# A change to a kernel

A Trainium2 kernel in raw Bass. Each change is traced through the code before it is run; then its result is given, and at the end why.

## The inputs

From the reference program:

~~~python
D_MODEL = 1024
BATCH = 1
SEQ = 256
DEPTH = 2
HEAD_DIM = 64
N_SB = 6
N_DSA = 6
N_IDX = 8
IDX_DIM = 64
TOPK_MAX = 256
N_HG = 4
HG_DK = 128
HG_DV = 64
D_FF = 4 * D_MODEL
ROPE_THETA = 500000.0
ROT_DIM = HEAD_DIM // 4
Q_BLOCK = 128
HG_CHUNK = 64
EPS = 1e-6
F_MIN = 1e-12
NEG = -1e30
W_SB = N_SB * HEAD_DIM
W_DSA = N_DSA * HEAD_DIM
W_HF = N_HG * HG_DK
W_HV = N_HG * HG_DV
IDX_SCALE = (IDX_DIM * N_IDX) ** -0.5
SPLITS = (W_SB, W_SB, W_SB,
          W_DSA, HEAD_DIM, HEAD_DIM,
          N_IDX * IDX_DIM, IDX_DIM, N_IDX,
          W_HF, W_HF, W_HV, W_HV,
          D_MODEL, D_MODEL, D_MODEL)
D_IN = sum(SPLITS)
N_MIXERS = 2
N_HY_LAYERS = (DEPTH + 1) // 2
N_AT_LAYERS = DEPTH // 2
D_MIX = D_MODEL
MEM_LEN = 256
MEM_HEADS = 4
D_MEM = MEM_HEADS * HEAD_DIM
D_MAIN = D_MIX - D_MEM
N_Q_HEADS = D_MAIN // HEAD_DIM
N_KV_HEADS = 4
GQA_GROUP = N_Q_HEADS // N_KV_HEADS
GRID_W = 64
ROPE_THETA_2 = 10000.0
ROPE_AXIS_DIM = HEAD_DIM // 2
HY_ORDER = 2
HY_SHORT = 3
def setup_inputs(seed=0):
    out = dict(first_inputs(seed))
    for name, value in second_inputs(seed + 1).items():
        if name != "x":
            out[name + "_2"] = value
    return out
def setup_inputs(seed=0):
    import zlib
    import numpy as np
    out = dict(_drawn_inputs(seed))
    spreads = {}
    factors = {'qn_dsa': 8.0,
     'kn_dsa': 8.0,
     'hgrn_lb': 3.936,
     'hgrn_onorm': 5.246,
     'ffn_norm_g_2': 3.47,
     'mem_norm_g_2': 8.0,
     'final_norm_g_2': 2.868,
     'hy_filt_b1_2': 5.543,
     'hy_filt_b2_2': 7.032,
     'hy_filt_freq_2': 8.0,
     'at_q_norm_g_2': 8.0,
     'at_k_norm_g_2': 8.0}
    for name, (base, spread) in spreads.items():
        noise = np.random.default_rng([zlib.crc32(name.encode()), seed]).standard_normal(out[name].shape)
        drawn = base * np.exp(spread * noise) if base else spread * noise
        out[name] = __import__('jax').numpy.asarray(drawn.astype(out[name].dtype))
    for name, factor in factors.items():
        out[name] = (out[name] * factor).astype(out[name].dtype)
    return out
~~~

## The kernel

This version passes the check below. Parts that the changes do not touch are left out, as marked.

~~~python
import math
from contextlib import ExitStack, contextmanager
import numpy as np
import concourse.bass as bass
from concourse import mybir
F32 = mybir.dt.float32
I32 = mybir.dt.int32
ALU = mybir.AluOpType
ACT = mybir.ActivationFunctionType
AX = mybir.AxisListType.X
P = 128
T = 256
NT = T // P
D = 1024
ND = D // P
DEPTH = 2
HD = 64
# ... lines 18 to 25 left out
ROT = HD // 4
# ... lines 27 to 38 left out
D_MAIN = 768
NM = D_MAIN // P
N_QH, N_KV, N_MEM = 12, 4, 4
N_EXP = 16
# ... lines 43 to 46 left out
ORD = 2
NC2 = ORD * D_MAIN
SLOTS = 6
MORE = 6
SLOT = 3072
TINY = -3.0e38
class Counter:
    def __init__(self, prog, name, start=0):
        self.prog, self.name, self.count = prog, name, start
        self.sem = prog.nc.alloc_semaphore(name)
        prog.counters.append(self)
    def mark(self):
        return Mark(self, self.count, self.prog.loop)
class Mark:
    def __init__(self, counter, count, loop):
        self.counter, self.count, self.loop = counter, count, loop
# ... lines 63 to 75 left out
        self.prog, self.eng, self.name = prog, eng, name
        self.sig = Counter(prog, "s_" + name)
# ... lines 78 to 91 left out
    def done(self, inst, counter=None):
        s = counter or self.sig
        inst.then_inc(s.sem, 1)
        s.count += 1
        return s.mark()
# ... lines 97 to 99 left out
class Program:
    def __init__(self, nc, per_iteration):
# ... lines 102 to 107 left out
        self.sp = Engine(self, nc.sync, "sp")
        self.engines = (self.pe, self.act, self.dve, self.pool)
        self.used = Counter(self, "used", SLOTS)
        nc.tensor.sem_inc(self.used.sem, SLOTS)
        self.landed = [Counter(self, f"landed{i}") for i in range(SLOTS + MORE)]
        self.ring = nc.alloc_sbuf_tensor("ring", [P, SLOTS, SLOT], F32)
# ... lines 114 to 118 left out
    def meet(self):
        marks = [e.sig.mark() for e in self.engines] + [self.used.mark()]
        for e in self.engines:
            e(*[m for m in marks if m.count])
        self.free_marks = [[] for _ in range(4)]
# ... lines 124 to 142 left out
    def dma(self, engine, name, pairs, *after):
        s = Counter(self, f"in_{name}")
        engine(*after)
        for to, of in pairs:
            engine.eng.dma_start(to, of).then_inc(s.sem, 16)
            s.count += 16
        return s.mark()
    def unit(self, src, rows, cols):
        slot = self.order.pop(0)
        self.order.append(slot)
        ring, at = slot
# ... lines 154 to 161 left out
    def grow(self, more):
        self.pe.eng.sem_inc(self.used.sem, MORE)
        self.used.count += MORE
        self.order += [(more, i) for i in range(MORE)]
# ... lines 166 to 168 left out
    def take(self):
        i = self.free_order.pop(0)
        self.pe(*self.free_marks[i])
        return i, self.psum[:, i, :, :]
    def give(self, i, *marks):
        self.free_marks[i] = list(marks)
        self.free_order.append(i)
class Kernel:
    def __init__(self, nc, per_iteration, ins, consts, out, probe=None):
        self.nc, self.ins, self.c, self.out = nc, ins, consts, out
        self.prog = Program(nc, per_iteration)
        p = self.prog
        self.PE, self.A, self.V, self.G = p.pe, p.act, p.dve, p.pool
        self.probes = probe
        self.room, self.names, self.fillers = ExitStack(), {}, []
    def probe(self, name, ap, *after):
        if self.probes is not None:
            o = self.nc.dram_tensor("dbg_" + name, tuple(ap.shape), F32, kind="ExternalOutput").ap()
            self.probes.append("dbg_" + name)
            m = self.prog.dma(self.G, "dbg_" + name, [(o, ap)], *after)
            self.G(m)
    def sb(self, name, shape, dt=F32):
        self.names[name] = self.names.get(name, 0) + 1
        name += f"_{self.names[name]}" if self.names[name] > 1 else ""
        return self.room.enter_context(self.nc.sbuf_tensor(name, shape, dt))
# ... lines 194 to 205 stand in the diff
        m = V.done(V.eng.tensor_scalar(out, ss, 1.0 / n, EPS, ALU.mult, ALU.add))
        A(m)
        m = A.done(A.eng.activation(out, out, ACT.Sqrt))
        V(m)
        return V.done(V.eng.reciprocal(out, out))
# ... lines 211 to 213 left out
    def normed_rows(self, x, xn, *after):
        V, A = self.V, self.A
        self.sqrt_table()
        V(*after)
        for tt in range(NT):
            A(*after[tt:tt + 1])
            m = A.done(A.eng.activation(xn[:, tt, :], x[:, tt, :], ACT.Square,
                                        accum_out=self.ss[:, tt:tt + 1]))
        m = self.rstd(self.ss[:, 0:NT], D, self.rs[:, 0:NT], m)
        A(m)
        V(m)
        for tt in range(NT):
            rs = self.rs[:, tt:tt + 1]
            mv = V.done(V.eng.tensor_scalar(xn[:, tt, 0:D // 2], x[:, tt, 0:D // 2], rs, None, ALU.mult))
            ma = A.done(A.eng.activation(xn[:, tt, D // 2:], x[:, tt, D // 2:], ACT.Copy, scale=rs))
        return mv, ma
    def turned(self, xn, xT, gain, *after):
        PE, A, V, p = self.PE, self.A, self.V, self.prog
# ... lines 232 to 255 left out
        for _ in range(n):
# ... lines 257 to 262 left out
    def project_T(self, src, xT, cols, evacuate):
        PE, p = self.PE, self.prog
        u = self.unit(src, ND, cols)
        n = cols // P
        i, ps = p.take()
        for c in range(n):
            o = ps[:, c // 2, (c % 2) * T:(c % 2) * T + T]
            for d in range(ND):
                if d == ND // 2:
                    PE(*self.xT_late)
                last = PE.eng.matmul(o, u[:, d, c * P:(c + 1) * P], xT[:, d, :],
                                     start=d == 0, stop=d == ND - 1)
        m = PE.done(last, p.used)
        flat = ps.rearrange("p a (b t) -> p (a b) t", t=T)[:, 0:n, :]
        p.give(i, *evacuate(n, flat, m))
    def project(self, src, xT, cols, evacuate):
        PE, p = self.PE, self.prog
        u = self.unit(src, ND, cols)
        i, ps = p.take()
# ... lines 282 to 289 left out
    def copy_to(self, dst, engine=None, scale=None):
        at = [0]
        def evacuate(n, ps, m):
            o = dst[:, at[0]:at[0] + n, :]
            at[0] += n
            return [self.copy(o, ps, m, engine, scale)]
        return evacuate
    def copy(self, o, i, m, engine=None, scale=None):
        engine = engine or self.A
        engine(m)
        if engine is self.A:
            r = engine.done(engine.eng.activation(o, i, ACT.Copy, scale=1.0 if scale is None else scale))
        elif scale is None:
            r = engine.done(engine.eng.tensor_copy(o, i))
        else:
            r = engine.done(engine.eng.tensor_scalar(o, i, scale, None, ALU.mult))
        self.m_copy = r
        return r
    def accumulate(self, srcs, lhsT, x, ready):
        PE, V, p = self.PE, self.V, self.prog
        PE(*ready(0))
        i, pa = p.take()
        j, pb = p.take()
        pair = (pa, pb)
        for n, (src, at, rows) in enumerate(srcs):
            PE(*(ready(n) if n else ()))
            u = self.unit(src, rows, D)
            end = n == len(srcs) - 1
            steps = [(r, tt) for r in range(rows) for tt in range(NT)]
            if end:
                steps.sort(key=lambda s: s[1])
            for r, tt in steps:
                for h in range(2):
                    last = PE.eng.matmul(pair[tt][:, h, :], lhsT[:, at + r, tt * P:(tt + 1) * P],
                                         u[:, r, h * 512:(h + 1) * 512],
                                         start=n == 0 and r == 0, stop=end and r == rows - 1)
                if end and (r, tt) == (rows - 1, 0):
                    m0 = PE.done(last)
            m1 = PE.done(last, p.used)
        marks = []
        for tt, m in ((0, m0), (1, m1)):
            V(m)
            marks.append(V.done(V.eng.tensor_tensor(x[:, tt, :], x[:, tt, :],
                                                    pair[tt].rearrange("p a b -> p (a b)"), ALU.add)))
        p.give(i, marks[0])
        p.give(j, marks[1])
        return marks
    def row_panels(self, w, n, first=0):
        out, at = [], first
        while at < n:
            r = min(3, n - at)
            out.append((w[at * P:(at + r) * P, :], at, r))
            at += r
        return out
    def setup(self):
        p, c, ins, sb = self.prog, self.c, self.ins, self.sb
        PE, A, V, G = self.PE, self.A, self.V, self.G
        self.ident = sb("ident", [P, P])
        self.x = sb("x", [P, NT, D])
        self.xT = sb("xT", [P, ND, T])
        self.xn = sb("xn", [P, NT, D])
# ... lines 351 to 354 left out
        m_x = p.dma(A, "x", [(self.x[:, :, :], ins["x"][0].rearrange("(a p) d -> p a d", p=P))])
        self.m_ident = p.dma(A, "ident", [(self.ident[:, :], c["ident"])])
        rows, at = [], 0
        self.col = {}
        for name in ("norm_mix", "norm_mlp", "hgrn_lb", "mix_norm_g_2", "ffn_norm_g_2", "mem_norm_g_2"):
            a = ins[name]
            n = math.prod(a.shape) // P
            flat = a.rearrange("a (b p) -> (a b) p", p=P) if len(a.shape) == 2 else a.rearrange("(b p) -> b p", p=P)
            rows.append((at, n, flat))
# ... lines 364 to 370 stand in the diff
        m = p.dma(p.sp, "rows", pairs)
        PE(m, self.m_ident)
        i, ps = p.take()
        PE.eng.transpose(ps[:, 0, 0:at], rowbuf[0:at, 0, :], self.ident[0:at, 0:at])
        m = PE.done(PE.eng.transpose(ps[:, 0, P:P + n_short], rowbuf[0:n_short, 1, :],
                                     self.ident[0:n_short, 0:n_short]))
        V(m)
        V.done(V.eng.tensor_copy(self.par[:, 0, 0:at], ps[:, 0, 0:at]))
        m_par = V.done(V.eng.tensor_copy(self.par[:, 1, 0:n_short], ps[:, 0, P:P + n_short]))
        p.give(i, m_par)
        self.m_par = m_par
        self.m_x = m_x
    def gains(self, name, l=0):
        at = self.col[name] + l * ND
        return self.par[:, 0, at:at + ND]
    def block1_memory(self):
        sb, p, c, A, G = self.sb, self.prog, self.c, self.A, self.G
        self.gate = sb("gate", [P, 4 * ND, T])
        self.mixT = sb("mixT", [P, ND, T])
# ... lines 390 to 397 left out
        self.work = sb("work", [P, NT, T])
        self.top8 = sb("top8", [P, NT, 8])
# ... lines 400 to 409 left out
        self.ones = sb("ones", [P, T])
# ... lines 411 to 420 left out
        V = self.V
# ... lines 422 to 432 left out
        at = self.col["hgrn_lb"]
# ... lines 434 to 454 left out
    def layer_vectors(self, l):
        p, V, G, ins = self.prog, self.V, self.G, self.ins
# ... lines 457 to 467 left out
    def held_back(self, t, *marks):
        G = self.G
# ... lines 470 to 472 left out
        PE, A, V, p = self.PE, self.A, self.V, self.prog
        PE(self.m_sqk)
        i, ps = p.take()
# ... lines 476 to 489 left out
        V.done(V.eng.scalar_tensor_tensor(out=e, in0=z, scalar=0.0, in1=e, op0=ALU.max, op1=ALU.add))
# ... lines 491 to 496 left out
    def sb_weights(self, c):
        PE, A, G = self.PE, self.A, self.G
        i, ps, e, m = self.sb_state[c]
# ... lines 500 to 516 left out
        PE, p = self.PE, self.prog
        e, m = self.sb_state[c]
        PE(m, self.m_sv)
        i, ps = p.take()
# ... lines 521 to 533 left out
    def branch(self, k, w, nrow, oT, after):
        PE, V, G, p = self.PE, self.V, self.G, self.prog
# ... lines 536 to 560 left out
    def dsa_rows(self):
        V, G = self.V, self.G
# ... lines 563 to 602 left out
    def dsa_turn(self):
        PE, p, d = self.PE, self.prog, self.dsa
# ... lines 605 to 613 left out
        for g in range(0, 9, 4):
# ... lines 615 to 621 left out
            flat = ps.rearrange("p a (b t) -> p (a b) t", t=T)
# ... lines 623 to 632 left out
    def dsa_index(self, tt):
        PE, A, V, G, p = self.PE, self.A, self.V, self.G, self.prog
# ... lines 635 to 637 left out
        hs = 4 if tt else 8
# ... lines 639 to 667 left out
    def dsa_select(self):
        V = self.V
# ... lines 670 to 674 left out
        for r in range(K_TOP // 8):
            src = self.score if r == 0 else self.work
            for tt in range(NT):
                if r:
                    V.eng.wait_ge(step, n_step - 1)
                V.eng.max(out=self.top8[:, tt, :], in_=src[:, tt, 0:(tt + 1) * P]).then_inc(step, 1)
# ... lines 681 to 697 left out
    def dsa_attend(self, tt):
        PE, A, V, p = self.PE, self.A, self.V, self.prog
# ... lines 700 to 702 left out
        slots = [0, 2, 1, 3, 4, 5] if tt else [0, 2, 4, 1, 3, 5]
# ... lines 704 to 735 left out
        for kt in range(tt + 1):
# ... lines 737 to 746 left out
        i, ps = p.take()
# ... lines 748 to 761 left out
        A, V = self.A, self.V
# ... lines 763 to 776 left out
    def hg_level(self, m_, w, free):
        A, V = self.A, self.V
        def halves(t):
# ... lines 780 to 794 left out
        PE, V, p = self.PE, self.V, self.prog
# ... lines 796 to 817 left out
    def hg_small(self):
        PE, V, p = self.PE, self.V, self.prog
        part = self.gatebuf
# ... lines 821 to 866 left out
        PE, A, V, p = self.PE, self.A, self.V, self.prog
        self.fill()
        PE(self.m_att, self.m_hvg)
        i, ps = p.take()
# ... lines 871 to 893 left out
        i, ps = p.take()
# ... lines 895 to 901 left out
    def mlp(self, l, ds):
        A, V, G, p, ins = self.A, self.V, self.G, self.prog, self.ins
        xn = self.normed_rows(self.x, self.xn, *self.m_xs)
        ready = self.turned(self.xn, self.xT, self.gcur[:, ND:], *xn)
        self.PE(*ready)
        hid, at = self.gate, [0]
        self.hid_marks = []
        def evacuate(n, ps, m):
            o = hid[:, at[0]:at[0] + n, :]
            at[0] += n
# ... lines 912 to 914 left out
            self.hid_marks.append(V.done(V.eng.tensor_tensor(o, o, o, ALU.mult)))
            return [m]
        w = ins["w_up"][ds(l, 1), :, :].rearrange("a d n -> (a d) n")
        for c in range(0, D_FF, 384):
            n = min(384, D_FF - c)
            self.project_T(w[:, c:c + n], self.xT, n, evacuate)
        w = ins["w_down"][ds(l, 1), :, :].rearrange("a d n -> (a d) n")
        self.m_xs = self.accumulate(self.row_panels(w, D_FF // P), hid, self.x,
                                    lambda n: [self.hid_marks[n]])
        self.sqrt_table()
    def block1(self):
        p, ins, A, V, PE = self.prog, self.ins, self.A, self.V, self.PE
        self.block1_memory()
# ... lines 928 to 934 stand in the diff
        self.topk_step = p.nc.alloc_semaphore("topk_step")
        with p.loop_of("layers", DEPTH) as l:
            self.sb_state, self.sb_free = {}, [None, None]
            self.hw_free = [None, None]
            self.m_sc = [None] * NT
            self.m_rel = self.m_lg = self.m_pt = None
            self.m_mix = {}
            xn = self.normed_rows(self.x, self.xn)
# ... lines 943 to 945 left out
            ready = self.turned(self.xn, self.xT, self.gcur[:, 0:ND], *xn)
            PE(*ready)
            w = ins["w_in"][ds(l, 1), :, :].rearrange("a d n -> (a d) n")
            xT = self.xT
            self.project_T(w[:, C_SQ:C_SQ + 384], xT, 384, self.copy_to(self.sqT, scale=HD ** -0.5))
            self.project_T(w[:, C_SK:C_SK + 384], xT, 384, self.copy_to(self.skT))
            self.m_sqk = self.m_copy
            def evac(dst):
                def f(ps, m):
                    self.m_ev = self.copy(dst, ps, m)
                    return [self.m_ev]
                return f
            self.project(w[:, C_SV:C_SV + 384], xT, 384, evac(self.sv[:, :, :]))
# ... lines 959 to 973 left out
            at = [0]
# ... lines 975 to 1020 left out
            self.fillers[4:4] = [
                lambda: self.project(w[:, C_HI:C_HI + 256], xT, 256, evac(self.hvg[:, :, 0:256])),
                lambda: self.project(w[:, C_HI + 256:C_HI + 512], xT, 256, silu_hg)]
# ... lines 1024 to 1034 left out
            b_hg = self.branch(2, br["w_br_hgrn"], 2, self.hg_oT, lambda: [m_hg])
            next(b_hg)
            next(b_hg)
            self.m_xs = self.accumulate(self.row_panels(br["w_out"], ND), self.mixT, self.x,
                                        lambda n: [self.m_mix[4 if n else 0]])
            self.mlp(l, ds)
# ... lines 1041 to 1052 stand in the diff
        pairs = [(self.router[:, i], ins["router_w_2"][i].rearrange("(c p) e -> p c e", p=P)) for i in range(DEPTH)]
        self.m_c2 = p.dma(G, "consts2", pairs + [(self.iota[:, :], c["iota"])])
        self.att_free = [None, None]
    def memory_units(self):
# ... lines 1057 to 1065 stand in the diff
        out, last_job = [], None
        for n, job in enumerate(jobs + [None]):
            k, was = n % 2, (n - 1) % 2
            if job:
                tt, qT, kT, v, oT = job
                i, ps = p.take()
# ... lines 1072 to 1081 left out
            if last_job:
# ... lines 1083 to 1086 left out
                for kt in range(NT):
# ... lines 1088 to 1092 left out
                mv = self.copy(pt[:, 1].rearrange("p h q -> p (h q)"), pt_ps[:, 1, :], m, V)
# ... lines 1094 to 1104 left out
            if last_job:
                PE(ma, mv)
                j, o_ps = p.take()
                for h in range(4):
                    o = slice((h % 2) * HD, (h % 2 + 1) * HD)
                    q = (h % 2) * 2 + h // 2
                    for kt in range(NT):
                        last = PE.eng.matmul(o_ps[o, h % 2, (h // 2) * P:(h // 2 + 1) * P], v1(kt, h), pt[:, kt, q, :],
                                             start=kt == 0, stop=kt == NT - 1)
                m = PE.done(last)
                out = []
                for b, e in ((0, A), (1, V)):
                    o = slice(b * HD, (b + 1) * HD)
                    out.append(self.copy(oT1[o, :, tt1 * P:(tt1 + 1) * P],
# ... lines 1119 to 1122 left out
    def attend(self, jobs):
        for out in self.attend_steps(jobs):
            pass
        return out
    def half(self, h):
# ... lines 1128 to 1135 stand in the diff
        big = 1.5 * 2.0 ** 23
        hi = 6.28125
        V(m)
        V.done(V.eng.tensor_scalar(h, ps, bias, freq, ALU.add, ALU.mult))
        V(V.last)
        V.done(V.eng.tensor_scalar(tmp, h, 1 / (2 * math.pi), big, ALU.mult, ALU.add))
        V(V.last)
        V.done(V.eng.tensor_scalar(tmp, tmp, big, None, ALU.subtract))
        for part in (hi, 2 * math.pi - hi):
            V(V.last)
            V.done(V.eng.scalar_tensor_tensor(out=h, in0=tmp, scalar=-part, in1=h, op0=ALU.mult, op1=ALU.add))
# ... lines 1147 to 1151 left out
    def hyena_filters(self):
        p, ins, c, sb = self.prog, self.ins, self.c, self.sb
        PE, A, V, G = self.PE, self.A, self.V, self.G
        with self.scope():
            featsT = sb("featsT", [N_FEAT, T])
            w1 = sb("w1", [N_FEAT, FILT])
# ... lines 1158 to 1165 stand in the diff
            ones = self.mainT[:, 7, 0:P]
            mem = sb("mem", [P, NT, D])
            n = NT * 2 * 384
# ... lines 1169 to 1178 stand in the diff
            m_ones = V.done(V.eng.memset(ones, 1.0))
            A(m_mem)
            V(m_mem)
            xn = self.normed_rows(mem, self.xn)
            A(*xn)
            PE(*self.turned(self.xn, self.xT, self.gains("mem_norm_g_2"), *xn))
# ... lines 1185 to 1193 left out
            PE(m_ones, self.m_dft)
            m_mag = m_taps = None
            m_filt = []
            for o in range(ORD):
                for q in range(2):
                    blk = slice(o * D_MAIN + q * 384, o * D_MAIN + (q + 1) * 384)
                    for tt in range(NT):
                        i, ps = p.take()
                        for d in range(2):
                            at = (2 * o + d) * D_MAIN + q * 384
# ... lines 1204 to 1263 left out
    def spectrum(self, z, zf, m):
        PE, A, V, p = self.PE, self.A, self.V, self.prog
        PE(*m)
        marks = []
        for fc in range(4):
# ... lines 1269 to 1276 left out
            marks.append(m)
        return marks
    def filtered(self, o, zf, pf, tmp, marks):
        V, G = self.V, self.G
        sp = self.spec
        V(*marks)
        G(*marks, V.last)
        for b in range(2):
            c = slice(b * 384, (b + 1) * 384)
            k = slice(o * D_MAIN + b * 384, o * D_MAIN + (b + 1) * 384)
            for f in range(2):
                mg = G.done(G.eng.tensor_tensor(tmp[:, f, c], zf[:, 2 + f, c], sp[:, 2 + f, k], ALU.mult))
            V.done(V.eng.tensor_tensor(pf[0][:, :, c], zf[:, 0:2, c], sp[:, 0:2, k], ALU.mult))
            V.done(V.eng.tensor_tensor(pf[1][:, :, c], zf[:, 0:2, c], sp[:, 2:4, k], ALU.mult))
            V(V.last, mg)
            V.done(V.eng.tensor_tensor(pf[0][:, :, c], pf[0][:, :, c], tmp[:, :, c], ALU.subtract))
            V(V.last)
            V.done(V.eng.tensor_tensor(tmp[:, 0, c], zf[:, 2, c], self.spec_i0[:, k], ALU.mult))
            V.done(V.eng.tensor_tensor(tmp[:, 1, c], zf[:, 3, c], sp[:, 1, k], ALU.mult))
            V(V.last)
            yield V.done(V.eng.tensor_tensor(pf[1][:, :, c], pf[1][:, :, c], tmp[:, :, c], ALU.add))
    def hyena(self):
# ... lines 1299 to 1313 stand in the diff
            PE(*self.turned(self.xn, self.xT, self.gains("mix_norm_g_2", 0), *self.m_xn))
            w = ins["hy_w_in_2"][0]
            sw = self.par[:, 1, :]
            uc_marks = {}
            def streams(c0):
                def f(n, ps, m):
                    m = self.copy(uT[:, c0:c0 + n, 1:T + 1], ps, m, A)
                    V(m)
                    for k in range(c0, c0 + n):
                        o = ucT[:, k, :]
                        V.done(V.eng.tensor_scalar(o, uT[:, k, 0:T], sw[:, k:k + 1], None, ALU.mult))
                    for j in (1, 2):
                        for k in range(c0, c0 + n):
                            V(V.last)
                            uc_marks[k] = V.done(V.eng.scalar_tensor_tensor(
                                out=ucT[:, k, :], in0=uT[:, k, j:j + T], scalar=sw[:, j * NU + k:j * NU + k + 1],
                                in1=ucT[:, k, :], op0=ALU.mult, op1=ALU.add))
# ... lines 1331 to 1333 left out
            for c0 in order:
                self.project_T(w[:, c0 * P:(c0 + 3) * P], self.xT, 384, streams(c0))
            chunks = list(range(NM)) + list(range(2 * NM, 3 * NM))
# ... lines 1337 to 1351 left out
            pf = [ucT[:, k:k + NM, :].rearrange("p a b -> p (a b)").rearrange("p (a b) -> p a b", a=2) for k in (0, 2 * NM)]
            z = xv[:, :, D_MAIN:]
            A(*uc_marks.values())
            halves = list(self.filtered(0, zf, pf, tmp, self.spectrum(z, zf, xv_marks)))
            self.project_T(w[:, NU * P:NU * P + 256], self.xT, 256, self.copy_to(self.cqT))
            PE(self.m_copy)
            xz = []
            for b in range(2):
                PE(halves[b])
                i, ps = p.take()
                for tt in range(NT):
                    for fc in range(4):
                        last = PE.eng.matmul(ps[:, tt, 0:384], self.idft[:, fc, tt * P:(tt + 1) * P],
                                             pf[fc // 2][:, fc % 2, b * 384:(b + 1) * 384], start=fc == 0, stop=fc == 3)
# ... lines 1366 to 1369 left out
                p.give(i, m)
                xz.append(m)
            cross = self.attend_steps(self.cross_jobs(0))
            next(cross)
            marks = self.spectrum(z, zf, xz)
# ... lines 1375 to 1408 stand in the diff
            tmp = sb("tmp3", [P, 4, 512])
            dup = sb("dup", [P, NT, N_KV, 2, HD])
            qT = sb("qT", [P, NM, T])
            kT = sb("kT", [P, N_KV, T])
            m_in = p.dma(G, "gqa", [
                (gain[:, 0, :], ins["at_q_norm_g_2"].broadcast_to((P, HD))),
                (gain[:, 1, :], ins["at_k_norm_g_2"].broadcast_to((P, HD))),
                (cs[:, :, :, :, :], self.c["axial"])])
            PE(*self.turned(self.xn, self.xT, self.gains("mix_norm_g_2", 1), *self.m_xn))
            w = ins["at_w_in_2"][0]
            V(m_in)
            def rows(c0, heads, k):
# ... lines 1421 to 1428 left out
                m = V.done(V.eng.tensor_reduce(ss.rearrange("p (t h) -> p t h", t=NT),
                                               sq.rearrange("p t (h e) -> p t h e", e=HD), AX, ALU.add))
# ... lines 1431 to 1439 left out
                half = heads * HD // 2
# ... lines 1441 to 1462 left out
            self.project_T(w[:, W:W + 256], self.xT, 256, self.copy_to(self.cqT))
            PE(self.m_copy)
            m_cross = self.attend(self.cross_jobs(1))
            PE(*marks)
            srcs = [lambda tt, c=c: qkv[:, tt, c * P:(c + 1) * P] for c in range(NM)]
            srcs += [lambda tt, c=c: dup[:, tt, c].rearrange("p a b -> p (a b)") for c in range(N_KV)]
            dst = [qT[:, c, :] for c in range(NM)] + [kT[:, c, :] for c in range(N_KV)]
            for g, n in ((0, 4), (4, 2), (6, 4)):
# ... lines 1471 to 1475 left out
                o = qT[:, g:g + n, :] if g < NM else kT[:, g - NM:g - NM + n, :]
                m = self.copy(o, ps.rearrange("p a (b t) -> p (a b) t", t=T)[:, 0:n, :], m)
                p.give(i, m)
            PE(m)
            per = N_QH // N_KV
            jobs = [(tt, lambda h, g=g: qT[self.half(h), 2 * g + h // 2, :],
                     lambda h, g=g: kT[self.half(h), (4 * g + h) // per, :],
# ... lines 1483 to 1515 stand in the diff
            for tt in range(NT):
                for d in range(ND):
                    if d == ND // 2:
                        PE(*self.xT_late)
                    last = PE.eng.matmul(ps[:, 0, tt * N_EXP:(tt + 1) * N_EXP], self.xT[:, d, tt * P:(tt + 1) * P],
                                         self.router[:, i, d, :], start=d == 0, stop=d == ND - 1)
# ... lines 1522 to 1525 left out
            lg = ps[:, 0, 0:NT * N_EXP].rearrange("p (a e) -> p a e", a=NT)
            V.done(V.eng.tensor_reduce(s[:, 0:NT], lg, AX, ALU.max))
            V(V.last)
            m = V.done(V.eng.tensor_tensor(af, lg, s[:, 0:NT].unsqueeze(2).broadcast_to((P, NT, N_EXP)), ALU.subtract))
# ... lines 1530 to 1533 left out
            V.done(V.eng.tensor_reduce(s[:, 4:4 + NT], af, AX, ALU.add))
# ... lines 1535 to 1537 left out
            m = V.done(V.eng.tensor_tensor(af, af, s[:, 4:4 + NT].unsqueeze(2).broadcast_to((P, NT, N_EXP)), ALU.mult))
            PE(m)
            k, ps = p.take()
            for tt in range(NT):
                last = PE.eng.transpose(ps[0:N_EXP, 0, tt * P:(tt + 1) * P], aff[:, tt, :], self.ident[:, :])
            m = PE.done(last)
            V(m)
            m = V.done(V.eng.tensor_copy(affT, ps[0:N_EXP, 0, 0:T]))
            p.give(k, m)
            for r in range(CAP // 8):
                src = affT if r == 0 else work
                V(V.last)
                V.done(V.eng.max(out=top8[:, :], in_=src))
                V(V.last)
                V.done(V.eng.match_replace(out=work, in_to_replace=top8[:, :], in_values=src, imm_value=TINY))
# ... lines 1553 to 1561 stand in the diff
                last = PE.eng.transpose(ps[:, 0, tt * N_EXP:(tt + 1) * N_EXP], slot[:, tt * P:(tt + 1) * P], self.ident[0:N_EXP, 0:N_EXP])
            m = PE.done(last)
            V(m)
            m = V.done(V.eng.tensor_copy(slots[:, :, :], ps[:, 0, 0:NT * N_EXP].rearrange("p (a e) -> p a e", a=NT)))
            p.give(k, m)
            V(m, self.m_c2)
            for tt in range(NT):
                pk = pick[:, tt].rearrange("p (e r) -> p e r", r=CAP)
                V.done(V.eng.tensor_tensor(pk, slots[:, tt, :].unsqueeze(2).broadcast_to((P, N_EXP, CAP)),
                                           self.iota[:, :].unsqueeze(1).broadcast_to((P, N_EXP, CAP)), ALU.is_equal))
            V(V.last)
            for tt in range(NT):
                pk, sh = (t[:, tt].rearrange("p (e r) -> p e r", r=CAP) for t in (pick, share))
                m = V.done(V.eng.tensor_tensor(sh, pk, aff[:, tt, :].unsqueeze(2).broadcast_to((P, N_EXP, CAP)), ALU.mult))
# ... lines 1576 to 1582 left out
            m = self.copy(shareT[:, :, :], ps.rearrange("p a (b t) -> p (a b) t", t=T), m)
# ... lines 1584 to 1589 left out
    def expert_group(self, i, g, ds, pick, pick_g, shareT, share_g, xgT, sig, hid, hidT, y, gain):
        p, ins = self.prog, self.ins
        PE, A, V = self.PE, self.A, self.V
# ... lines 1593 to 1595 left out
        k, ps = p.take()
# ... lines 1597 to 1611 left out
        ky, py = p.take()
# ... lines 1613 to 1634 left out
        def down(e):
# ... lines 1636 to 1646 left out
            for r0 in range(0, NM, 3):
                u = self.unit(w[r0 * P:(r0 + 3) * P, :], 3, D)
                for r in range(3):
                    j, c = (r0 + r) // 2, (r0 + r) % 2
                    for b in range(2):
                        last = PE.eng.matmul(py[32 * e:32 * e + 32, b, :], hidT[:, e % 2, c, 32 * j:32 * j + 32],
                                             u[:, r, b * 512:(b + 1) * 512], start=r0 + r == 0, stop=r0 + r == NM - 1)
                m = PE.done(last, p.used)
# ... lines 1655 to 1661 left out
        ma = self.copy(y[:, 0, :], py[:, 0, :], m, A)
        mv = self.copy(y[:, 1, :], py[:, 1, :], m, V)
        p.give(ky, ma, mv)
        PE(ma, mv)
        self.m_xs = []
        for tt in range(NT):
            k, ps = p.take()
            for b in range(2):
                last = PE.eng.matmul(ps[:, b, :], share_g[:, tt * P:(tt + 1) * P], y[:, b, :], start=True, stop=True)
            m = PE.done(last)
            V(m)
            m = V.done(V.eng.tensor_tensor(self.x[:, tt, :], self.x[:, tt, :], ps.rearrange("p a b -> p (a b)"), ALU.add))
            p.give(k, m)
# ... lines 1675 to 1684 stand in the diff
            g = self.sb("final_gain", [P, D])
            m = p.dma(self.G, "final", [(g[:, :], self.ins["final_norm_g_2"].unsqueeze(0).broadcast_to((P, D)))])
            V(m, *self.m_xn)
            stored = Counter(p, "stored")
            out = self.out[0].rearrange("(a p) d -> p a d", p=P)
            for tt in range(NT):
                m = V.done(V.eng.tensor_tensor(self.xn[:, tt, :], self.xn[:, tt, :], g[:, :], ALU.mult))
                self.prog.sp(m)
                self.nc.sync.dma_start(out[:, tt, :], self.xn[:, tt, :]).then_inc(stored.sem, 16)
                stored.count += 16
            self.prog.sp(stored.mark())
    def run(self):
        self.setup()
        with self.scope():
# ... lines 1699 to 1703 left out
def constants():
# ... lines 1705 to 1719 left out
    half = ROT // 2
# ... lines 1721 to 1751 left out
def build(new_bass, arrays):
    per_iteration = {}
    for _ in range(2):
        nc = new_bass()
        aps = {n: nc.dram_tensor(n, a.shape, F32, kind="ExternalInput").ap() for n, a in arrays.items()}
        ins = {n[3:]: a for n, a in aps.items() if n.startswith("in_")}
# ... lines 1758 to 1769 left out
~~~

## The check

Each version is built for the chip and then run in the instruction-level simulator with its race detector on. The run must end, and the outputs must be finite and agree with the reference within bounds. A version can fail by a data race, a semaphore race, a deadlock, NaN or inf, wrong values, a read of memory that it has not written, or a refusal by the build. The simulator fills memory that was never written with NaN and refuses most reads of bytes that still belong to an earlier tile. The race detector takes semaphore waits and drains, with what follows from them, as order. Queue order serves between TensorE's matmuls and transposes, except in the row-tile case below; on another engine it does not order a compute instruction's write after an earlier compute instruction's read, whatever the distance. It also counts as data races, when nothing orders them, two engines on one PSUM bank and 32-partition quadrant, reads included; two matmuls from different row tiles of one tiling mode into one bank and quadrant; and two Pool instructions in which different Q7 cores both read or both write the same 16 partitions, the cores being counted from each operand's start partition. A wait on an engine's compute instruction covers its earlier compute instructions. Most reads of SBUF or PSUM bytes last written under another tensor's name are refused, padding included.

## Change 1, to the kernel above

~~~diff
--- before.py
+++ after.py
@@ -194,12 +194,17 @@
     def flat(self, t):
         return t[:, :, :].rearrange("p a b -> p (a b)")
     @contextmanager
-    def scope(self):
+    def scope(self, meet=True):
         outer = self.room
         with ExitStack() as self.room:
             yield
-            self.prog.meet()
+            if meet:
+                self.prog.meet()
         self.room = outer
+    def grow_ring(self):
+        p = self.prog
+        p.pe(*[e.last for e in p.engines], p.used.mark())
+        p.grow(self.sb("more_ring", [P, MORE, SLOT]))
     def rstd(self, ss, n, out, after):
         V, A = self.V, self.A
         V(after)
@@ -364,7 +369,7 @@
             self.col[name] = at
             at += n
         n_short = 3 * 3 * NM
-        rowbuf = sb("rowbuf", [P, 2, P])
+        rowbuf = self.xn[:, 0, 0:2 * P].rearrange("p (a b) -> p a b", a=2)
         self.par = sb("par", [P, 2, P])
         pairs = [(rowbuf[a:a + n, 0, :], f) for a, n, f in rows]
         pairs.append((rowbuf[0:n_short, 1, :], ins["hy_short_w_2"][0].rearrange("a (b p) -> (a b) p", p=P)))
@@ -928,7 +933,7 @@
         self.gatebuf = self.big2[:, :, :]
         self.hg_oT = self.skT[:, 0:2, :]
         self.dsa_oT = self.sqT[:, :, :]
-        A(self.m_x)
+        A(self.m_x, self.m_par)
         V(self.m_x)
         p.sp(self.m_x)
         ds = bass.ds
@@ -1041,12 +1046,11 @@
     def block2_memory(self):
         sb, p, ins, c = self.sb, self.prog, self.ins, self.c
         G, V, PE = self.G, self.V, self.PE
-        self.mkT = sb("mkT", [P, DEPTH, 2, T])
-        self.mv = sb("mv", [P, DEPTH, NT, N_MEM * HD])
+        self.mkT, self.mv = [None, sb("mkT1", [P, 2, T])], [None, sb("mv1", [P, NT, N_MEM * HD])]
         self.router = sb("router", [P, DEPTH, ND, N_EXP])
         self.iota = sb("iota", [P, CAP])
         self.mainT = sb("mainT", [P, ND, T])
-        self.cqT = sb("cqT", [P, 2, T])
+        self.low = sb("low", [P, 3 * NM + 4, T])
         self.prob = self.flat(self.xn).rearrange("p (k h t) -> p k h t", k=2, h=4)
         self.probT = self.flat(self.xT).rearrange("p (k a h q) -> p k a h q", k=2, a=NT, h=4)
         self.st = sb("st", [P, 64])
@@ -1057,9 +1061,9 @@
         units = []
         for i in range(DEPTH):
             w = self.ins["w_mem_kv_2"][i]
-            units.append(lambda w=w, i=i: self.project_T(w[:, 0:256], self.xT, 256, self.copy_to(self.mkT[:, i])))
+            units.append(lambda w=w, i=i: self.project_T(w[:, 0:256], self.xT, 256, self.copy_to(self.mkT[i])))
             units.append(lambda w=w, i=i: self.project(w[:, 256:512], self.xT, 256,
-                                                       lambda ps, m: [self.copy(self.mv[:, i], ps, m)]))
+                                                       lambda ps, m: [self.copy(self.mv[i][:, :, :], ps, m)]))
         return units
     def attend_steps(self, jobs):
         PE, A, V, p, scale = self.PE, self.A, self.V, self.prog, HD ** -0.5
@@ -1128,8 +1132,8 @@
         return slice((h % 2) * HD, (h % 2 + 1) * HD)
     def cross_jobs(self, i):
         return [(tt, lambda h: self.cqT[self.half(h), h // 2, :],
-                 lambda h: self.mkT[self.half(h), i, h // 2, :],
-                 lambda kt, h: self.mv[:, i, kt, h * HD:(h + 1) * HD], self.mainT[:, NM:NM + 2, :])
+                 lambda h: self.mkT[i][self.half(h), h // 2, :],
+                 lambda kt, h: self.mv[i][:, kt, h * HD:(h + 1) * HD], self.mainT[:, NM:NM + 2, :])
                 for tt in range(NT)]
     def sine(self, ps, bias, freq, h, tmp, m):
         A, V = self.A, self.V
@@ -1158,8 +1162,9 @@
             w2 = sb("w2", [FILT, FILT])
             w3 = sb("w3", [FILT, 4 * D_MAIN])
             vec = sb("vec", [FILT, 3])
-            decay = sb("decay", [P, NT, D_MAIN])
-            hs = sb("hs", [P, NT, NC2])
+            streams = self.low[:, 0:3 * NM, :].rearrange("p a b -> p (a b)")
+            hs = streams[:, 0:NT * NC2].rearrange("p (a n) -> p a n", a=NT)
+            decay = streams[:, NT * NC2:].rearrange("p (a n) -> p a n", a=NT)
             hd = sb("hd", [P, NT, NC2])
             h1, h2 = self.cqT[0:FILT, 0, :], self.cqT[0:FILT, 1, :]
             tmp = self.mainT[0:FILT, 6, :]
@@ -1169,10 +1174,11 @@
             taps, mag = (self.flat(t)[:, 0:n].rearrange("p (a d n) -> p a d n", a=NT, d=2) for t in (self.xn, mem))
             rn = self.flat(self.mainT)[:, 0:384]
             skip = self.spec_i0[0:1, :]
-            m_mem = p.dma(p.sp, "mem", [(mem[:, :, :], ins["mem_2"][0].rearrange("(a p) d -> p a d", p=P))], G.last)
+            p.sp(*[e.last for e in p.engines])
+            m_mem = p.dma(p.sp, "mem", [(mem[:, :, :], ins["mem_2"][0].rearrange("(a p) d -> p a d", p=P))])
             m = p.dma(p.sp, "filt", [
                 (featsT[:, :], c["featsT"]), (w1[:, :], ins["hy_filt_w1_2"][0]), (w2[:, :], ins["hy_filt_w2_2"][0]),
-                (w3[:, :], ins["hy_filt_w3_2"][0]), (decay[:, :, :], c["decay"]),
+                (w3[:, :], ins["hy_filt_w3_2"][0]), (decay, c["decay"]),
                 (skip, ins["hy_skip_2"].rearrange("a o c -> a (o c)"))]
                 + [(vec[:, k:k + 1], ins[n].rearrange("a f -> f a")) for k, n in
                    enumerate(("hy_filt_b1_2", "hy_filt_b2_2", "hy_filt_freq_2"))])
@@ -1299,15 +1305,16 @@
         p, ins, sb = self.prog, self.ins, self.sb
         PE, A, V, G = self.PE, self.A, self.V, self.G
         NU = 3 * NM
-        with self.scope():
+        ucT, self.idft = self.low[:, 0:NU, :], self.low[:, NU:NU + 4, :]
+        with self.scope(meet=False):
+            self.cqT = sb("cqT", [P, 2, T])
+            self.mkT[0], self.mv[0] = sb("mkT0", [P, 2, T]), sb("mv0", [P, NT, N_MEM * HD])
             self.dft = sb("dft", [P, NT, 2 * T])
-            self.idft = sb("idft", [P, 4, T])
             self.spec = sb("spec", [P, 4, NC2])
             self.spec_i0 = sb("spec_i0", [P, NC2])
             self.m_dft = p.dma(G, "dft", [(self.dft[:, :, :], self.c["dft"]), (self.idft[:, :, :], self.c["idft"])])
             self.hyena_filters()
             uT = sb("uT", [P, NU, T + 2])
-            ucT = sb("ucT", [P, NU, T])
             xv = sb("xv", [P, NT, 2 * D_MAIN])
             V.done(V.eng.memset(uT[:, :, 0:1], 0.0))
             V.done(V.eng.memset(uT[:, :, T + 1:T + 2], 0.0))
@@ -1375,34 +1382,37 @@
             next(cross)
             m_cross = next(cross)
             halves = list(self.filtered(1, zf, pf, tmp, marks))
-            def ready(n):
-                if n == 0:
-                    return m_cross
-                b = n - 1
-                PE(halves[b])
-                i, ps = p.take()
-                for q in range(3):
-                    for fc in range(4):
-                        last = PE.eng.matmul(ps[:, q // 2, (q % 2) * T:(q % 2) * T + T],
-                                             pf[fc // 2][:, fc % 2, (3 * b + q) * P:(3 * b + q + 1) * P],
-                                             self.idft[:, fc, :], start=fc == 0, stop=fc == 3)
-                m = PE.done(last)
-                V(m)
-                m = V.done(V.eng.tensor_tensor(self.mainT[:, 3 * b:3 * b + 3, :],
-                                               ps.rearrange("p a (b t) -> p (a b) t", t=T)[:, 0:3, :],
-                                               ucT[:, NM + 3 * b:NM + 3 * b + 3, :], ALU.mult))
-                p.give(i, m)
-                return [m]
-            w = ins["w_out_2"][0]
-            panels = self.row_panels(w, ND, NM) + self.row_panels(w, NM)
-            self.m_xs = self.accumulate(panels, self.mainT, self.x, ready)
-            self.m_xn = self.normed_rows(self.x, self.xn, *self.m_xs)
+        def ready(n):
+            if n == 0:
+                return m_cross
+            b = n - 1
+            PE(halves[b])
+            if b == 1:
+                self.grow_ring()
+            i, ps = p.take()
+            for q in range(3):
+                for fc in range(4):
+                    last = PE.eng.matmul(ps[:, q // 2, (q % 2) * T:(q % 2) * T + T],
+                                         pf[fc // 2][:, fc % 2, (3 * b + q) * P:(3 * b + q + 1) * P],
+                                         self.idft[:, fc, :], start=fc == 0, stop=fc == 3)
+            m = PE.done(last)
+            V(m)
+            m = V.done(V.eng.tensor_tensor(self.mainT[:, 3 * b:3 * b + 3, :],
+                                           ps.rearrange("p a (b t) -> p (a b) t", t=T)[:, 0:3, :],
+                                           ucT[:, NM + 3 * b:NM + 3 * b + 3, :], ALU.mult))
+            p.give(i, m)
+            return [m]
+        w = ins["w_out_2"][0]
+        panels = self.row_panels(w, ND, NM) + self.row_panels(w, NM)
+        self.m_xs = self.accumulate(panels, self.mainT, self.x, ready)
+        self.m_xn = self.normed_rows(self.x, self.xn, *self.m_xs)
     def gqa(self):
         p, ins, sb = self.prog, self.ins, self.sb
         PE, A, V, G = self.PE, self.A, self.V, self.G
         NH = N_QH + N_KV
         W = (NH + N_KV) * HD
-        with self.scope():
+        with self.scope(meet=False):
+            self.cqT = sb("cqT", [P, 2, T])
             qkv = sb("qkv", [P, NT, W])
             gain = sb("gain", [P, 2, HD])
             cs = sb("cs", [P, NT, 2, 2, 16])
@@ -1483,33 +1493,38 @@
                      lambda kt, h, g=g: qkv[:, kt, (NH + (4 * g + h) // per) * HD:(NH + (4 * g + h) // per + 1) * HD],
                      self.mainT[:, 2 * g:2 * g + 2, :]) for g in range(3) for tt in range(NT)]
             m = self.attend(jobs)
-            self.m_xs = self.accumulate(self.row_panels(ins["w_out_2"][1], ND), self.mainT, self.x, lambda n: m + m_cross)
-            self.m_xn = self.normed_rows(self.x, self.xn, *self.m_xs)
+        PE(*m, *m_cross)
+        self.grow_ring()
+        self.m_xs = self.accumulate(self.row_panels(ins["w_out_2"][1], ND), self.mainT, self.x, lambda n: [])
+        self.m_xn = self.normed_rows(self.x, self.xn, *self.m_xs)
     def experts(self, i):
         p, ins, sb = self.prog, self.ins, self.sb
         PE, A, V, G = self.PE, self.A, self.V, self.G
         NG = N_EXP // 4
+        self.prog.meet()
         with self.scope():
             aff = sb("aff", [P, NT, N_EXP])
-            affT, work = (self.cqT[0:N_EXP, k, :] for k in range(2))
-            main, xT = self.flat(self.mainT), self.flat(self.xT)
+            top8 = sb("top8b", [N_EXP, 8])
+            slots = sb("slots", [P, NT, N_EXP])
+            low, main, xT = (self.flat(t) for t in (self.low, self.mainT, self.xT))
+            at = [0]
+            def part(*shape):
+                n = math.prod(shape)
+                at[0] += n
+                v = low[:, at[0] - n:at[0]]
+                if len(shape) == 1:
+                    return v
+                names = "abc"[:len(shape)]
+                return v.rearrange(f"p ({' '.join(names)}) -> p {' '.join(names)}", **dict(zip(names[:-1], shape)))
+            affT, work, slot, ones = (part(T)[0:N_EXP, :] for _ in range(4))
+            pick_g, share_g = part(NT, P), part(T)
+            sig, hid, y, hidT = part(2, 256), part(2, 256), part(2, 512), part(2, 2, 96)
             W = N_EXP * CAP
             pick = main[:, 0:NT * W].rearrange("p (a w) -> p a w", a=NT)
             share = main[:, NT * W:2 * NT * W].rearrange("p (a w) -> p a w", a=NT)
             shareT = xT[:, 0:NG * T].rearrange("p (a t) -> p a t", a=NG)
             xgT = xT[:, NG * T:NG * T + ND * P].rearrange("p (a t) -> p a t", a=ND)
-            slot = sb("slot", [N_EXP, T])
-            ones = sb("ones3", [N_EXP, T])
-            top8 = sb("top8b", [N_EXP, 8])
-            slots = sb("slots", [P, NT, N_EXP])
-            pick_g = sb("pick_g", [P, NT, P])
-            share_g = sb("share_g", [P, T])
-            sig = sb("sig", [P, 2, 256])
-            hid = sb("hid", [P, 2, 256])
-            hidT = sb("hidT", [P, 2, 2, 96])
-            y = sb("y", [P, 2, 512])
-            p.grow(sb("more_ring", [P, MORE, SLOT]))
-            m_ones = V.done(V.eng.memset(ones[:, :], 1.0))
+            m_ones = V.done(V.eng.memset(ones, 1.0))
             gain = self.gains("ffn_norm_g_2", i)
             PE(*self.turned(self.xn, self.xT, gain, *self.m_xn), self.m_c2)
             k, ps = p.take()
@@ -1553,9 +1568,9 @@
             V(V.last)
             V.done(V.eng.tensor_scalar(work, work, 2 * NEG, None, ALU.is_lt))
             V(V.last, m_ones)
-            V.done(V.eng.tensor_tensor_scan(slot[:, :], ones[:, :], work, 0.0, ALU.mult, ALU.add))
+            V.done(V.eng.tensor_tensor_scan(slot, ones, work, 0.0, ALU.mult, ALU.add))
             V(V.last)
-            m = V.done(V.eng.tensor_tensor(slot[:, :], slot[:, :], work, ALU.mult))
+            m = V.done(V.eng.tensor_tensor(slot, slot, work, ALU.mult))
             PE(m)
             k, ps = p.take()
             for tt in range(NT):
@@ -1675,10 +1690,10 @@
             self.m_xs.append(m)
     def block2(self):
         self.block2_memory()
-        self.hyena()
-        self.experts(0)
-        self.gqa()
-        self.experts(1)
+        for i, mixer in enumerate((self.hyena, self.gqa)):
+            with self.scope():
+                mixer()
+                self.experts(i)
     def finish(self):
         p, V, A = self.prog, self.V, self.A
         with self.scope():
~~~

### Trace

1. Hunks in order.
- `scope(meet=True)` may skip the meet. `grow_ring` makes PE wait on every engine's `last` and on `used`, then allocates `more_ring`.
- `rowbuf` becomes a view of `xn`, and ACT also waits `m_par`.
- `mkT` and `mv` split per layer; `low` [P,22,256] is new; `cqT` moves into the mixers.
- `hs` and `decay` become views of `low`; SP waits on all engines before the `mem` load.
- `ucT` and `idft` become views of `low`. The closing accumulates run after the mixer scopes, with `grow_ring`.
- `experts` starts with a meet and carves its small buffers from `low`. `block2` has one scope per layer.

2. `rowbuf`. The rows DMA writes `xn[:, 0, 0:256]`, and the view gives [P,2,128] as before. The next writer of `xn` in view is ACT's Square in `normed_rows`. Could it overtake the PE transposes? PE waits the DMA, V waits the transposes before its copies, `m_par` is V's second copy, and `A(self.m_x, self.m_par)` precedes the loop. V writes `xn` only after `m`, which follows ACT's squares. The chain DMA, PE, V, ACT is complete.

3. Shapes in `low`. One partition holds 22*256 = 5632 floats. `streams` is 18*256 = 4608: `hs` takes 2*1536 = 3072, `decay` the remaining 1536 = 2*768. `idft` starts at 4608, so its load is disjoint from the filter load. In `experts`, four parts of 256 make 1024; `pick_g` and `share_g` bring 1536; `sig`, `hid`, `y`, `hidT` add 512+512+1024+384, ending at 3968. `part(2, 2, 96)` uses names a, b, c with a=2, b=2, which is consistent. The 16-row parts start at partition 0, so operands of the scan and the elementwise ops share a start quadrant.

4. Ordering in `low`. `hs` and `decay` are last read in `hyena_filters`, whose own `with self.scope():` still meets on exit. V's first write to `ucT` therefore follows all engines. The DMA on SP into `decay` could hit block 1 memory, since `meet` does not cover SP; `p.sp(*[e.last for e in p.engines])` covers it. The `idft` load is issued by Pool, which has met. `experts` writes `ones` at low offset 768 while `pf`/`ucT` might still be read; `self.prog.meet()` precedes that memset. All writes and reads carry the name `low`, so the stale-name rule is not touched.

5. New tensors' first use. `cqT` is allocated before `hyena_filters`, which uses it for `h1`, `h2`. `mkT[0]` and `mv[0]` are set before `memory_units` runs its lambdas; index 1 stays outside the layer scopes and survives until `cross_jobs(1)`. `mkT[i][half, h // 2, :]` drops one index, matching the lost dimension. In `gqa`, `cqT` is written by `copy_to` and waited by `PE(self.m_copy)`.

6. `grow_ring` in hyena. Panels are rows 6-7, 0-2, 3-5, so n runs 0, 1, 2. At n=2, b=1: PE waits `halves[1]`, then the last of PE, ACT, V, Pool, and all `used` marks. Is anything freed still read later? After this point the code reads `pf` and `ucT` (low), `idft` (low) and `mainT`; `zf`, `tmp`, `xv`, `spec` and `cqT` belong to instructions already issued, hence covered. Both `filtered` generators were exhausted by `list`. PE instructions that carry the `used` increment instead of `sig` are covered by `p.used.mark()`.

7. Counting `used`. Say N units have been issued at the grow. All are marked done, as each panel ends with `PE.done(last, p.used)`, so `used` is 6+N. `grow` adds 6, giving N+12, and appends six slots behind the old ring. Units N to N+5 take old slots, all free; N+6 is the first in `more_ring`. The unit's wait line is left out. With one release per slot in order it needs N+7, reachable only after PE's increment. PE's `sem_inc` is a sequencer instruction that does not wait for engine completion, but explicit completion waits stand before it, so the release is sound. Unit N+12 would need N+13, the release of unit N. The code that removes the extra slots is unseen; its caller is not in the changed lines.

8. Can it stall? PE waits on V, ACT and Pool work issued earlier, whose PE inputs were issued earlier too. SP's waits for ring slots only need PE releases; its other waits are on work issued earlier. No printed cycle. PSUM: two slots held by `accumulate`, one taken by `ready`, four exist.

9. `gqa`. The old per-panel `m + m_cross` is replaced by `PE(*m, *m_cross)` and the full wait in `grow_ring`. `lambda n: []` unpacks to an empty wait. `qT`, `kT`, `qkv` and `dup` are no longer read afterwards. The `normed_rows` that follows writes `xn` after V's accumulate marks, hence after the PE work that followed every reader of `prob`.

10. Scope nesting. On leaving the mixer scope `self.room` returns to the layer scope, so `more_ring` lives through `experts`. The layer scope then meets before `gqa` allocates over it, and its Pool DMA follows that meet. The extra `meet` clears `free_marks` only after all engines have waited.

11. Space, bytes per partition. Base: ring 73728, ident 512, x/xT/xn 24576, par 1024; `mkT1` and `mv1` 4096, router 1024, iota 128, mainT 8192, low 22528, st 256. Sum 136064, plus unseen small tensors H. With `more_ring` 73728 and aff/top8b/slots 288, experts stands at 210080+H. The old filter phase, with FILT 64: the new one is 136064 + 40960 (cqT, mkT0, mv0, dft, spec, spec_i0) + about 34316 = 211340+H. The old one held the same plus `rowbuf` 1024, as `hs`+`decay` equal `ucT` at 18432: 212364+H. That fitted, so 210080+H fits. The hyena body also drops by 1024. `gqa` adds about 35840 to the base, well below. No refusal for space.

12. Weighing. No printed access is unordered, unwritten or misshapen. The riskiest new access is SP's first load into `more_ring` over the unmet hyena tensors; it is closed by `p.pe(*[e.last for e in p.engines], p.used.mark())` before the increment. Remaining doubt lies in unseen ring bookkeeping, where an earlier grow could disturb the removal of slots. The forecast is a pass.

Verdict before the run: it passes the check (chance of passing: 79 in 100).

### Result

The version passed the check.

## Why change 1 passed

A near version failed with a semaphore race:

~~~text
SemaphoreRace: SP (I-6997) waits for semaphore $105 used >= 115, which can be met by PE (I-4382) (incremented it to 115) and also by PE (I-4385) (incremented it to 121): on hardware the wait may pass after either.
~~~

From that version to this one:

~~~diff
--- before.py
+++ after.py
@@ -204,5 +204,5 @@
     def grow_ring(self):
         p = self.prog
-        p.pe(*[e.last for e in p.engines if e.sig.count])
+        p.pe(*[e.last for e in p.engines], p.used.mark())
         p.grow(self.sb("more_ring", [P, MORE, SLOT]))
     def rstd(self, ss, n, out, after):
~~~

The riskiest place is the grow inside hyena's last accumulate. `ready(2)` has `b == 1` and calls `self.grow_ring()` just after panel n = 1, whose last matmul signals only through `m1 = PE.done(last, p.used)`. `e.last` does not cover it: PE's latest `sig` mark there comes from `ready(1)`, before that panel.

`grow` then issues `self.pe.eng.sem_inc(self.used.sem, MORE)`. By the Trainium skill's PSUM page, semaphore operations run on the sequencer, which waits for earlier engine instructions to be dispatched, not completed. So the +6 can land before the matmul's own +1.

The near version lacked `p.used.mark()`. Its message fits: I-4382 brings `used` to 115 and I-4385 to 121 (115 + 6), and SP's wait for 115 can be met by either. Likely these are panel n = 1's last matmul and this grow; the message names no lines.

Now PE waits for the full count before adding 6, so 115 can only come from the matmul. Before the change, grow stood in `experts` after the mixer scope's `meet()`, which includes `self.used.mark()`. On a chip the early +6 could let SP refill a slot that a matmul still reads (not run). The deciding rule is the message's, and the page supports it.

The trace in hindsight. Step 7 decided it, with step 6's remark that PE instructions carrying `used` are "covered by `p.used.mark()`". The byte sums recount: 136064, 210080, 211340, 212364. With N = 109 the step's 6+N is the message's 115 and N+12 its 121. The step followed unit N+6 into the new ring. The unit at risk is N+5, which on the step's own count waits for N+6, the message's 115. Step 7 rested on `unit`'s left-out wait line and the unseen slot removal, and step 11 on unseen small tensors. The pass settles the doubt on space at the build and the one on slot bookkeeping in the simulator.

To carry over. When a credit increment issued by PE's sequencer moves away from a full meet, check that it is ordered after the increments that each open wait counts, for example by a PE wait on the credit semaphore's own count, or else after that wait, since earlier marks of another semaphore miss later matmuls that signal only through the credit semaphore.
